# A change to a kernel

A Trainium2 kernel in Tile for eight cores. Each change is traced through the code before it is run; then its result is given, and at the end why.

## The inputs

From the reference program:

~~~python
D_MODEL = 1024
BATCH = 1
SEQ = 1024
DEPTH = 1
D_SSM = 1024
D_ATTN = 1024
D_MIX = D_SSM + D_ATTN
SSM_HEAD_DIM = 64
SSM_HEADS = D_SSM // SSM_HEAD_DIM
SSM_GROUPS = 2
SSM_HPG = SSM_HEADS // SSM_GROUPS
D_STATE = 128
D_CONV = 5
CHUNK = 128
CONV_CH = D_SSM + 2 * SSM_GROUPS * D_STATE
ATTN_HEAD_DIM = 64
ATTN_HEADS = D_ATTN // ATTN_HEAD_DIM
KV_HEADS = 4
Q_PER_KV = ATTN_HEADS // KV_HEADS
WINDOW = 128
BLK = 128
NUM_BUCKETS = 32
MAX_DISTANCE = 128
MAX_EXACT = 8
EPS = 1e-6
NEG_INF = -1e30
PROJ_SIZES = [
    D_SSM,
    CONV_CH,
    2 * SSM_HEADS,
    ATTN_HEADS * ATTN_HEAD_DIM,
    KV_HEADS * ATTN_HEAD_DIM,
    KV_HEADS * ATTN_HEAD_DIM,
    D_ATTN,
]
D_PROJ = int(sum(PROJ_SIZES))
PROJ_SPLITS = [int(s) for s in np.cumsum(PROJ_SIZES)[:-1]]
kernel_name = "hymba_ssd_swa_bidir_layer"
_drawn_inputs = setup_float32
def setup_float32(seed: int = 0) -> dict:
    key = jax.random.key(0)
    ks = jax.random.split(key, 16)
    f32 = jnp.float32
    x = jax.random.normal(ks[0], (BATCH, SEQ, D_MODEL), f32)
    norm_in_g = 1.0 + 0.02 * jax.random.normal(ks[1], (D_MODEL,), f32)
    w_in = jax.random.normal(ks[2], (D_MODEL, D_PROJ), f32) * D_MODEL ** -0.5
    conv_w = jax.random.normal(ks[3], (D_CONV, CONV_CH), f32) * D_CONV ** -0.5
    conv_b = 0.02 * jax.random.normal(ks[4], (CONV_CH,), f32)
    dt0 = jnp.exp(jax.random.uniform(ks[5], (2, SSM_HEADS), f32,
                                     math.log(1e-3), math.log(1e-1)))
    dt_bias = dt0 + jnp.log(-jnp.expm1(-dt0))
    a_log = jnp.log(jax.random.uniform(ks[6], (2, SSM_HEADS), f32, 1.0, 16.0))
    d_skip = 1.0 + 0.1 * jax.random.normal(ks[7], (SSM_HEADS,), f32)
    ssd_norm_g = 1.0 + 0.02 * jax.random.normal(ks[8], (D_SSM,), f32)
    rel_bias = 0.1 * jax.random.normal(ks[9], (NUM_BUCKETS, ATTN_HEADS), f32)
    sink = 0.5 * jax.random.normal(ks[10], (ATTN_HEADS,), f32)
    attn_norm_g = 1.0 + 0.02 * jax.random.normal(ks[11], (D_ATTN,), f32)
    w_out = jax.random.normal(ks[12], (DEPTH, D_MIX, D_MODEL), f32) * D_MIX ** -0.5
    final_norm_g = 1.0 + 0.02 * jax.random.normal(ks[13], (D_MODEL,), f32)
    return {"x": x, "norm_in_g": norm_in_g, "w_in": w_in, "conv_w": conv_w,
            "conv_b": conv_b, "dt_bias": dt_bias, "a_log": a_log, "d_skip": d_skip,
            "ssd_norm_g": ssd_norm_g, "rel_bias": rel_bias, "sink": sink,
            "attn_norm_g": attn_norm_g, "w_out": w_out, "final_norm_g": final_norm_g}
def setup_float32(seed=0):
    import zlib
    import numpy as np
    out = dict(_drawn_inputs(seed))
    spreads = {}
    factors = {'conv_b': 3.514,
     'ssd_norm_g': 6.181,
     'sink': 8.0,
     'attn_norm_g': 5.653,
     'final_norm_g': 2.738}
    for name, (base, spread) in spreads.items():
        noise = np.random.default_rng([zlib.crc32(name.encode()), seed]).standard_normal(out[name].shape)
        drawn = base * np.exp(spread * noise) if base else spread * noise
        out[name] = __import__('jax').numpy.asarray(drawn.astype(out[name].dtype))
    for name, factor in factors.items():
        out[name] = (out[name] * factor).astype(out[name].dtype)
    return out
def setup_inputs():
    return {k: jnp.asarray(v).astype(jnp.bfloat16) for k, v in setup_float32(0).items()}
~~~

## The kernel

This version passes the check below. Parts that the changes do not touch are left out, as marked.

~~~python
import math
import numpy as np
import ml_dtypes
from concourse import mybir
import concourse.bass as bass
from concourse.replica_groups import get_cc_xor_peer_info
BF = mybir.dt.bfloat16
F32 = mybir.dt.float32
ACT = mybir.ActivationFunctionType
ALU = mybir.AluOpType
AX = mybir.AxisListType
ET = mybir.EngineType
GROUPS = [list(range(8))]
EPS = 1e-6
_dbg = None
def dump(name, ap):
    if _dbg is not None:
        _dbg(name, ap)
def input_shard_spec():
    return {"x": (None, ("core_a", "core_b", "hbm"), None)}
def _consts():
    t = np.arange(128)
# ... lines 23 to 42 left out
def kernel(tc, ins, outs):
    nc = tc.nc
    out = outs[0]
    V, S, P, T = nc.vector, nc.scalar, nc.gpsimd, nc.tensor
    cst_d = nc.inline_tensor(_consts(), name="cst_tab")
    vd = nc.dram_tensor("vd_scratch", [16, 512], BF)
# ... lines 49 to 51 left out
    def peer(logical, node, x):
        q = get_cc_xor_peer_info(logical, x, node_id_4=node)
        return dict(pid=q.peer_pid, routing_id=q.peer_routing_id, dma_engine_mask=q.peer_dma_mask)
    def ndma(logical, node, x):
        return bin(peer(logical, node, x)["dma_engine_mask"]).count("1")
    def ring_send(cc, recv, to_next, to_prev):
        for arm in tc.SwitchCoreId([ET.Pool], n=256):
            r = arm.logical % 8
            if r < 7:
                cc.remote_dma(to_next[0], to_next[1], remote_sem=recv, **peer(arm.logical, arm.node_id_4, r ^ (r + 1)))
            if r > 0:
                cc.remote_dma(to_prev[0], to_prev[1], remote_sem=recv, **peer(arm.logical, arm.node_id_4, r ^ (r - 1)))
    def ring_wait(cc, recv, acquire):
        for arm in tc.SwitchCoreId([ET.Pool], n=256):
            r = arm.logical % 8
            n = 0
            for o in (r - 1, r + 1):
                if 0 <= o < 8:
                    n += ndma(arm.logical ^ r ^ o, arm.node_id_4, r ^ o)
            cc.wait_inc(recv, n, acquire=acquire)
    with tc.sbuf_pool(name="sb", bufs=1) as sb, tc.psum_pool(name="ps", bufs=1) as ps, \
            tc.manual_schedule(engines={ET.PE, ET.DVE, ET.Activation, ET.Pool, ET.SP}):
        SHARE = {"every": "dg", "Wo0": "Wbc", "Wo1": "Wxs0", "Wo2": "Wxs1", "Wo3": "Wq0", "Sf": "af", "Sb": "ab",
                 "snd2": "Wkv", "yd": "E", "oat": "xhn",
                 "zs": "gin", "mine": "xn1", "res": "Wz0", "fin": "Wz1", "car": "Wkv", "carb": "xhn2", "gfin": "xs", "gas": "xn1", "th0": "xpre", "th1": "Wq1"}
        def st(shape, dt, name):
            return sb.tile(shape, dt, name=name, tag=SHARE.get(name, name))
        def pa(name, shape=(128, 512), dt=F32):
            return ps.tile(list(shape), dt, name=name, tag="A", bufs=6)
        def pt(name, shape=(128, 1024), dt=BF):
            return ps.tile(list(shape), dt, name=name, tag="T", bufs=2)
        def evac(out_ap, in_ap, eng):
            if eng == "V":
                V.tensor_copy(out=out_ap, in_=in_ap)
            else:
                S.activation(out_ap, in_ap, ACT.Copy)
        def after(inst, dep, why):
            tc.add_manual_dep(inst.ins, dep.ins.name,
                              mybir.DependencyInfo(mybir.DependencyClass.Sync, mybir.DependencyReason.DATA), reason=why)
        chain = []
        def big(eng, **kw):
            d = eng.dma_start(**kw)
            if len(chain) >= 4:
                after(d, chain[-4], "load window")
            chain.append(d)
            return d
        def wload(name, c0, n):
            t = st([128, 8, n], BF, name)
            for hh in range(4):
                big(nc.sync, out=t[:, hh * 2:(hh + 1) * 2, :],
                    in_=w_in[hh * 256:(hh + 1) * 256, c0:c0 + n].rearrange("(k p) c -> p k c", p=128))
            return t
        cst = st([128, 768], BF, "cst")
        oht = st([33, 512], BF, "oht")
        rb = st([33, 16], BF, "rb")
        cwr = st([6, 1536], BF, "cwr")
        cbr = st([1, 1024], BF, "cbr")
        gro = st([1, 1024], BF, "gro")
        gsm = st([16, 128], BF, "gsm")
        small = st([128, 96], BF, "small")
        cst32 = st([128, 4], F32, "cst32")
        P.memset(cst32[:, 0:1], EPS)
        P.memset(cst32[:, 1:2], 1.0)
        P.memset(cst32[:, 2:3], 4.0 * EPS)
        P.memset(cst32[:, 3:4], -0.5)
        NHALF = cst32[:, 3:4]
        P.memset(rb[:], 1.0)
        one_r = st([1, 128], BF, "one_r")
        P.memset(one_r[:], 1.0)
        EPSC = cst32[:, 0:1]
        ONE32 = cst32[:, 1:2]
        xh = st([4, 1024], BF, "xh")
        V.memset(xh[:], 0.0)
        knb = st([128, 2, 512], BF, "knb")
        V.memset(knb[:], 0.0)
        X1 = st([128, 1024], BF, "x1")
        nc.sync.dma_start(out=X1[:], in_=x[0, :, :])
        nc.scalar.dma_start(out=gro[:], in_=ins["norm_in_g"][:].unsqueeze(0))
        nc.sync.dma_start(out=cst[:], in_=cst_d[:, 0:768])
        S.preload_act_table_set("natural_log_exp_and_others")
        nc.scalar.dma_start(out=cwr[0:5, :], in_=ins["conv_w"][:, :])
        nc.scalar.dma_start(out=cwr[5:6, :], in_=ins["conv_b"][:].unsqueeze(0))
        I = cst[:, 0:128]
        ULE = cst[:, 128:256]
        UGE = cst[:, 256:384]
        SGT = cst[:, 384:512]
        SLT = cst[:, 512:640]
        ONES = cst[:, 640:768]
        Wkv = wload("Wkv", 3616, 512)
        Wbc = wload("Wbc", 2048, 544)
        nc.sync.dma_start(out=oht[:], in_=cst_d[0:33, 768:1280])
        nc.sync.dma_start(out=rb[0:32, :], in_=ins["rel_bias"][:, :])
        nc.sync.dma_start(out=small[:, 32:64], in_=ins["a_log"][:, :].flatten().partition_broadcast(128))
        nc.sync.dma_start(out=small[:, 0:32], in_=ins["dt_bias"][:, :].flatten().partition_broadcast(128))
        nc.sync.dma_start(out=cbr[:], in_=ins["conv_b"][0:1024].unsqueeze(0))
        Wxs = [wload("Wxs0", 1024, 512)]
        nc.sync.dma_start(out=small[:, 64:80], in_=ins["d_skip"][:].partition_broadcast(128))
        nc.sync.dma_start(out=small[:, 80:96], in_=ins["sink"][:].partition_broadcast(128))
        nc.sync.dma_start(out=gsm[0:8, :], in_=ins["ssd_norm_g"][:].rearrange("(k p) -> k p", p=128))
        nc.sync.dma_start(out=gsm[8:16, :], in_=ins["attn_norm_g"][:].rearrange("(k p) -> k p", p=128))
        Wxs.append(wload("Wxs1", 1536, 512))
        Wq = [wload("Wq0", 2592, 512)]
        biasT = st([128, 16, 384], BF, "biasT")
        kpad = st([128, 3, 4, 128], BF, "kpad")
        negA = st([128, 32], F32, "negA")
        def rstd_of(dst, ss, n):
            S.activation(dst, ss, ACT.Ln, scale=1.0 / n, bias=EPSC)
            S.activation(dst, dst, ACT.Exp, scale=-0.5)
        junk = st([128, 1024], BF, "junk")
        def normed(src, n, tag):
            ss = st([n, 1], F32, "ss" + tag)
            rs = st([n, 1], F32, "rs" + tag)
            S.activation(junk[0:n, :], src[:], ACT.Square, accum_out=ss[:])
            S.activation(rs[:], ss[:], ACT.Ln, scale=1.0 / 1024, bias=EPSC[0:n])
            S.activation(rs[:], rs[:], ACT.Exp, scale=-0.5)
            return rs
        gin = st([128, 1024], BF, "gin")
        gbs = []
        for i in range(2):
            gb = pa("gb")
            T.matmul(gb[:], one_r[:], gro[:, i * 512:(i + 1) * 512], start=True, stop=True)
            gbs.append(gb)
        for i in range(2):
            evac(gin[:, i * 512:(i + 1) * 512], gbs[i][:], "V")
        rs1 = normed(X1, 128, "1")
        xn1 = st([128, 1024], BF, "xn1")
        V.tensor_tensor(out=xn1[:], in0=X1[:], in1=gin[:], op=ALU.mult)
        cps = pa("cps", (128, 72))
        for t in range(12):
            T.matmul(cps[:, t * 6:(t + 1) * 6], cwr[:, t * 128:(t + 1) * 128], cst[0:6, 0:6], start=True, stop=True)
        cw = st([128, 12, 6], F32, "cw")
        V.tensor_copy(out=cw[:].rearrange("p a b -> p (a b)"), in_=cps[:])
        V.tensor_scalar(out=xn1[:], in0=xn1[:], scalar1=rs1[:], scalar2=None, op0=ALU.mult)
        warm = pa("warm")
        for i in range(3):
            T.matmul(warm[:], I, cst[:, 0:512], start=True, stop=True)
        dg = st([128, 12, 5, 128], BF, "dg")
        def diag(t, eng):
            if eng == "P":
                P.tensor_tensor(out=dg[:, t, :, :], in0=I.unsqueeze(1).to_broadcast([128, 5, 128]),
                                in1=cw[:, t, 0:5].unsqueeze(2).to_broadcast([128, 5, 128]), op=ALU.mult)
                return
            for k in range(5):
                if eng == "V":
                    V.tensor_scalar(out=dg[:, t, k, :], in0=I, scalar1=cw[:, t, k:k + 1], scalar2=None, op0=ALU.mult)
                else:
                    S.activation(dg[:, t, k, :], I, ACT.Copy, scale=cw[:, t, k:k + 1])
        OWN = slice(2, 130)
        HAL = slice(0, 132)
        edge = st([128, 2], F32, "edge")
        for arm in tc.SwitchCoreId([ET.Pool], n=256):
            r = arm.logical % 8
            P.memset(edge[:, 0:1], 1e30 if r == 0 else 0.0)
            P.memset(edge[:, 1:2], 1e30 if r == 7 else 0.0)
        hT = st([128, 8, 132], BF, "hT")
        rcv = st([128, 8, 264], BF, "rcv")
        cm = tc.collective(replica_groups=GROUPS, shared_outs=[xh[:], knb[:], rcv[:]], sems=3)
        cc = cm.__enter__()
        xrecv, krecv, recv = cc.sems
        ring_send(cc, xrecv, (xh[0:2, :], X1[126:128, :]), (xh[2:4, :], X1[0:2, :]))
        ring_wait(cc, xrecv, [xh[:]])
        for t in (10, 11):
            diag(t, "P")
        tp1 = pt("tpx1")
        for k in range(8):
            T.transpose(tp1[:, k * 128:(k + 1) * 128], xn1[:, k * 128:(k + 1) * 128], I)
        tpv = tp1[:].rearrange("p (k s) -> p k s", k=8)
        xhn = st([4, 1024], BF, "xhn")
        rsh = normed(xh, 4, "h")
        evac(hT[:, 0:4, 2:130], tpv[:, 0:4, :], "V")
        evac(hT[:, 4:8, 2:130], tpv[:, 4:8, :], "S")
        V.tensor_tensor(out=xhn[:], in0=xh[:], in1=gin[0:4, :], op=ALU.mult)
        V.tensor_scalar(out=xhn[:], in0=xhn[:], scalar1=rsh[:], scalar2=None, op0=ALU.mult)
        kvs = st([128, 512], BF, "kvs")
        kp = pa("kp", (128, 256))
        for hf in range(2):
            for k in range(8):
                T.matmul(kp[:, hf * 128:(hf + 1) * 128], Wkv[:, k, hf * 128:(hf + 1) * 128], hT[:, k, OWN], start=(k == 0), stop=(k == 7))
        evac(kvs[:, 0:256], kp[:], "S")
        vp = pa("vp", (128, 256))
        for k in range(8):
            T.matmul(vp[:], hT[:, k, OWN], Wkv[:, k, 256:512], start=(k == 0), stop=(k == 7))
        evac(kvs[:, 256:512], vp[:], "S")
        for t in (0, 1, 2, 3):
            diag(t, "P")
        ring_send(cc, krecv, (knb[:, 0, :], kvs[:]), (knb[:, 1, :], kvs[:]))
        P.memset(kpad[:], 0.0)
        S.activation(negA[:], small[:, 32:64], ACT.Exp)
        tph = pt("tph", (128, 32))
        for k in range(8):
            T.transpose(tph[:, k * 4:(k + 1) * 4], xhn[:, k * 128:(k + 1) * 128], I[0:4, 0:4])
        tphv = tph[:].rearrange("p (k s) -> p k s", k=8)
        evac(hT[:, :, 0:2], tphv[:, :, 0:2], "V")
        evac(hT[:, :, 130:132], tphv[:, :, 2:4], "V")
        vps = pa("vps", (16, 512))
        T.matmul(vps[:], rb[:], oht[:], start=True, stop=True)
        vsb = st([16, 512], BF, "vsb")
        dps = pa("dps", (128, 32))
        for k in range(8):
            T.matmul(dps[:], hT[:, k, OWN], Wbc[:, k, 512:544], start=(k == 0), stop=(k == 7))
        u = st([128, 32], F32, "u")
        V.tensor_tensor(out=u[:], in0=dps[:], in1=small[:, 0:32], op=ALU.add)
        nu = st([128, 32], F32, "nu")
        V.scalar_tensor_tensor(out=nu[:], in0=u[:], scalar=-1.0, in1=u[:], op0=ALU.mult, op1=ALU.min)
        eu = st([128, 32], F32, "eu")
        S.activation(eu[:], nu[:], ACT.Exp)
        lu = st([128, 32], F32, "lu")
        S.activation(lu[:], eu[:], ACT.Ln, bias=ONE32)
        diag(4, "S")
        diag(8, "V")
        dt = st([128, 32], F32, "dt")
        V.scalar_tensor_tensor(out=dt[:], in0=u[:], scalar=0.0, in1=lu[:], op0=ALU.max, op1=ALU.add)
        a = st([128, 32], BF, "a")
        V.scalar_tensor_tensor(out=a[:], in0=dt[:], scalar=-1.0, in1=negA[:], op0=ALU.mult, op1=ALU.mult)
        V.tensor_scalar(out=vsb[:], in0=vps[:], scalar1=-1.0, scalar2=None, op0=ALU.mult)
        xpre = st([128, 12, 132], BF, "xpre")
        def proj_pre(tiles, wt, c0, eng):
            pp = pa("pp_pre", (128, 3 * 132))
            n = len(tiles)
            for i, t in enumerate(tiles):
                for k in range(8):
                    T.matmul(pp[:, i * 132:(i + 1) * 132], wt[:, k, c0 + i * 128:c0 + (i + 1) * 128], hT[:, k, HAL],
                             start=(k == 0), stop=(k == 7))
            evac(xpre[:, tiles[0]:tiles[0] + n, :].rearrange("p a b -> p (a b)"), pp[:, 0:n * 132], eng)
        bc = st([128, 4, 128], BF, "bc")
        def conv_bc(i):
            pc = pa("pc", (128, 128))
            for k in range(5):
                T.matmul(pc[:], dg[:, 8 + i, k, :], xpre[:, 8 + i, k:k + 128], start=(k == 0), stop=(k == 4))
            S.activation(bc[:, i, :], pc[:], ACT.Silu, bias=cw[:, 8 + i, 5:6])
        xs = st([128, 1024], BF, "xs")
        def conv_xs(hf):
            pc = pa("pcx")
            T.matmul(pc[:], ONES[0:1, :], cbr[:, hf * 512:(hf + 1) * 512], start=True, stop=False)
            for t in range(4):
                for k in range(5):
                    T.matmul(pc[:, t * 128:(t + 1) * 128], xpre[:, hf * 4 + t, k:k + 128], dg[:, hf * 4 + t, k, :],
                             start=False, stop=(k == 4 and t == 3))
            S.activation(xs[:, hf * 512:(hf + 1) * 512], pc[:], ACT.Silu)
        proj_pre([8, 9], Wbc, 0, "V")
        diag(9, "V")
        proj_pre([10, 11], Wbc, 256, "V")
        cps2 = pa("cps2", (128, 96))
        T.matmul(cps2[:, 0:16], ULE, a[:, 0:16], start=True, stop=True)
        T.matmul(cps2[:, 16:32], UGE, a[:, 16:32], start=True, stop=True)
        T.matmul(cps2[:, 32:64], ONES, a[:], start=True, stop=True)
        T.matmul(cps2[:, 64:80], SGT, a[:, 0:16], start=True, stop=True)
        T.matmul(cps2[:, 80:96], SLT, a[:, 16:32], start=True, stop=True)
        ecs = st([128, 96], F32, "ecs")
        S.activation(ecs[:], cps2[:], ACT.Exp)
        S.preload_act_table_set("silu_and_others")
        af = st([128, 16, 128], BF, "af")
        ab = st([128, 16, 128], BF, "ab")
        def bc128(o, c, m, q, eng):
            hs = slice(q * 8, (q + 1) * 8)
            eng.tensor_tensor(out=o[:, hs, :], in0=a[:, c + q * 8:c + (q + 1) * 8].unsqueeze(2).to_broadcast([128, 8, 128]),
                              in1=m.unsqueeze(1).to_broadcast([128, 8, 128]), op=ALU.mult)
        wd = st([128, 32], F32, "wd")
        bc128(ab, 16, UGE, 0, V)
        V.tensor_tensor(out=wd[:], in0=dt[:], in1=ecs[:, 64:96], op=ALU.mult)
# ... lines 312 to 316 left out
        P.tensor_copy(out=shi, in_=cdv)
        P.tensor_tensor(out=slo, in0=cdv, in1=shi, op=ALU.subtract)
        for t in (5, 6, 7):
            diag(t, "P")
        bc128(af, 0, ULE, 1, P)
        for i in range(4):
            conv_bc(i)
        proj_pre([0, 1, 2], Wxs[0], 0, "V")
        proj_pre([3], Wxs[0], 384, "S")
        proj_pre([4, 5, 6], Wxs[1], 0, "V")
        proj_pre([7], Wxs[1], 384, "S")
        cbp = pa("cbp", (128, 256))
        for g in range(2):
            T.matmul(cbp[:, g * 128:(g + 1) * 128], bc[:, g, :], bc[:, 2 + g, :], start=True, stop=True)
        gps = pa("gps", (128, 16))
        T.matmul(gps[:], gsm[:], cst[0:16, 0:16], start=True, stop=True)
        gcol = st([128, 16], F32, "gcol")
        tpb = pt("tpb", (128, 256))
        for g in range(2):
            T.transpose(tpb[:, g * 128:(g + 1) * 128], bc[:, g, :], I)
        Bsn = st([128, 2, 128], BF, "Bsn")
        V.tensor_copy(out=Bsn[:].rearrange("p a b -> p (a b)"), in_=tpb[:])
        cbf = st([128, 2, 128], BF, "cbf")
        cbb = st([128, 2, 128], BF, "cbb")
        cbv = cbp[:].rearrange("p (g l) -> p g l", g=2)
        V.tensor_tensor(out=cbf[:], in0=cbv, in1=ULE.unsqueeze(1).to_broadcast([128, 2, 128]), op=ALU.mult)
        V.tensor_tensor(out=cbb[:], in0=cbv, in1=UGE.unsqueeze(1).to_broadcast([128, 2, 128]), op=ALU.mult)
        V.tensor_copy(out=gcol[:], in_=gps[:])
# ... lines 345 to 357 left out
        Xbd = st([128, 16, 64], BF, "Xbd")
        def xmul(o, w, c, g, eng):
            hs = slice(g * 8, (g + 1) * 8)
            eng.tensor_tensor(out=o[:, hs, :], in0=xs3[:, hs, :],
                              in1=w[:, c + g * 8:c + (g + 1) * 8].unsqueeze(2).to_broadcast([128, 8, 64]), op=ALU.mult)
        def state(g):
            for di, Xd in ((0, Xfd), (1, Xbd)):
                sp = pa("sp")
                T.matmul(sp[:], Bsn[:, g, :], Xd[:, g * 8:(g + 1) * 8, :].rearrange("p a b -> p (a b)"), start=True, stop=True)
                evac(snd[:, g * 4:(g + 1) * 4, di * 128:(di + 1) * 128], sp[:].rearrange("p (d f) -> p d f", d=4), "VS"[di])
# ... lines 368 to 370 left out
        zs = st([128, 1024], BF, "zs")
        gas = st([128, 1024], BF, "gas")
# ... lines 373 to 376 left out
        QP = {}
        def qproj(hf):
            QP[hf] = qp = pa("qp")
            for j in range(4):
                for k in range(8):
                    T.matmul(qp[:, j * 128:(j + 1) * 128], Wq[hf][:, k, j * 128:(j + 1) * 128], hT[:, k, OWN], start=(k == 0), stop=(k == 7))
        def q_evac(hf):
            qv = QP[hf][:].rearrange("p (a m s) -> p a m s", a=2, m=2)
            for e in range(2):
                for aa in range(2):
                    o_ = qT[aa * 64:(aa + 1) * 64, hf * 4 + e * 2:hf * 4 + e * 2 + 2, :]
                    i_ = qv[e * 64:(e + 1) * 64, aa]
                    if hf == 0:
                        V.tensor_scalar(out=o_, in0=i_, scalar1=-0.125, scalar2=None, op0=ALU.mult)
                    else:
                        S.activation(o_, i_, ACT.Copy, scale=-0.125)
        qproj(0)
        xmul(Xf, dt, 0, 0, P)
        xmul(Xb, dt, 16, 0, P)
        xmul(xsD, small, 64, 0, P)
        state(1)
        q_evac(0)
        inc = cc.remote_dma_broadcast_einops(rcv[:], snd[:], remote_sem=recv, rearrange="R p S f -> S p R f")
        ring_wait(cc, krecv, [knb[:]])
        cc.wait_inc(recv, inc, acquire=[rcv[:]])
        cm.__exit__(None, None, None)
        rdec = st([128, 8, 4], F32, "rdec")
        P.tensor_tensor(out=rdec[:, :, 0:2], in0=rcv[:, :, 256:258], in1=rcv[:, :, 260:262], op=ALU.add)
        P.tensor_tensor(out=rdec[:, ::-1, 2:4], in0=rcv[:, :, 258:260], in1=rcv[:, :, 262:264], op=ALU.add)
        S.preload_act_table_set("exp_and_others")
        E = st([128, 16, 128], BF, "E")
        def e_block(q):
            gp = pa("gp")
            T.matmul(gp[:], SGT, af[:, q * 4:(q + 1) * 4, :].rearrange("p a b -> p (a b)"), start=True, stop=False)
            T.matmul(gp[:], SLT, ab[:, q * 4:(q + 1) * 4, :].rearrange("p a b -> p (a b)"), start=False, stop=True)
            S.activation(E[:, q * 4:(q + 1) * 4, :].rearrange("p a b -> p (a b)"), gp[:], ACT.Exp)
        Sf = st([128, 16, 128], BF, "Sf")
        Sb = st([128, 16, 128], BF, "Sb")
        def s_mul(g):
            hs = slice(g * 8, (g + 1) * 8)
            V.tensor_tensor(out=Sf[:, hs, :], in0=E[:, hs, :], in1=cbf[:, g, :].unsqueeze(1).to_broadcast([128, 8, 128]), op=ALU.mult)
            V.tensor_tensor(out=Sb[:, hs, :], in0=E[:, hs, :], in1=cbb[:, g, :].unsqueeze(1).to_broadcast([128, 8, 128]), op=ALU.mult)
        snd2 = st([128, 8, 256], BF, "snd2")
        V.memset(snd2[:, 0, 0:128], 0.0)
        V.memset(snd2[:, 7, 128:256], 0.0)
        ctmp = st([128, 128], F32, "ctmp")
        def scan_f():
            for c in range(7):
                inc_ = rcv[:, c, 0:128]
                nxt = snd2[:, c + 1, 0:128]
                if c == 0:
                    P.tensor_copy(out=nxt, in_=inc_)
                    continue
                P.tensor_tensor(out=ctmp[:].rearrange("p (h d) -> p h d", h=2), in0=snd2[:, c, 0:128].rearrange("p (h d) -> p h d", h=2),
                                in1=rdec[:, c, 0:2].unsqueeze(2).to_broadcast([128, 2, 64]), op=ALU.mult)
                P.tensor_tensor(out=nxt, in0=ctmp[:], in1=inc_, op=ALU.add)
        def scan_b(lo, hi):
            for c in range(lo, hi):
                inc_ = rcv[:, 7 - c, 128:256]
                if c == 0:
                    V.tensor_copy(out=snd2[:, 6, 128:256], in_=inc_)
                    continue
                for h in range(2):
                    hs = slice(128 + h * 64, 192 + h * 64)
                    V.scalar_tensor_tensor(out=snd2[:, 6 - c, hs], in0=snd2[:, 7 - c, hs], scalar=rdec[:, c, 2 + h:3 + h],
                                           in1=rcv[:, 7 - c, hs], op0=ALU.mult, op1=ALU.add)
        for b, src in ((1, kvs[:, 0:256]), (0, knb[:, 0, 0:256]), (2, knb[:, 1, 0:256])):
            sv = src.rearrange("p (h s) -> p h s", h=2)
            V.tensor_copy(out=kpad[0:64, b, 0::2, :], in_=sv[0:64])
            V.tensor_copy(out=kpad[64:128, b, 1::2, :], in_=sv[64:128])
        vvb = [knb[:, 0, 256:512], kvs[:, 256:512], knb[:, 1, 256:512]]
        yd = st([128, 1024], F32, "yd")
        yps, yos = {}, {}
# ... lines 450 to 452 left out
        def y_diag(g):
            yps[g] = yp = pa("yp")
            T.matmul(yp[:], I, xsD[:, g * 8:(g + 1) * 8, :].rearrange("p a b -> p (a b)"), start=True, stop=False)
            for h in range(8):
                T.matmul(yp[:, h * 64:(h + 1) * 64], Sf[:, g * 8 + h, :], Xf[:, g * 8 + h, :], start=False, stop=False)
                T.matmul(yp[:, h * 64:(h + 1) * 64], Sb[:, g * 8 + h, :], Xb[:, g * 8 + h, :], start=False, stop=False)
        rcv2 = st([128, 8, 256], BF, "rcv2")
        r2v = rcv2[:].rearrange("p c (d f) -> p c d f", d=2)
        def a2a2():
            with tc.collective(replica_groups=GROUPS, shared_outs=[rcv2[:]], sems=1) as cc:
                (recv,) = cc.sems
                inc = cc.remote_dma_broadcast_einops(rcv2[:], snd2[:], remote_sem=recv, rearrange="R p S f -> S p R f")
                xmul(Xf, dt, 0, 1, P)
                xmul(Xb, dt, 16, 1, P)
                xmul(xsD, small, 64, 1, P)
                cc.wait_inc(recv, inc, acquire=[rcv2[:]])
        scan_f()
        every32 = st([128, 4096], F32, "every")
        qproj(1)
        q_evac(1)
        Wo = []
        for i in range(4):
            t = st([128, 4, 1024], BF, f"Wo{i}")
            r0 = i * 512
            for hh in range(4):
                big(nc.sync, out=t[:, hh:hh + 1, :], in_=w_out[0, r0 + hh * 128:r0 + (hh + 1) * 128, :].rearrange("(k p) c -> p k c", p=128))
            Wo.append(t)
        gfin = st([128, 1024], BF, "gfin")
        nc.sync.dma_start(out=gfin[:], in_=ins["final_norm_g"][:].partition_broadcast(128))
        nsk = st([128, 16], F32, "nsk")
        V.tensor_scalar(out=nsk[:], in0=small[:, 80:96], scalar1=-1.0, scalar2=None, op0=ALU.mult)
# ... lines 484 to 491 left out
        SP, LG, PB, PT_, OP = {}, {}, {}, {}, {}
        def hid(i):
            hf, j, aa = heads[i]
            return hf * 8 + aa * 4 + j
        def a_scores(i):
            hf, j, aa = heads[i]
            h = hid(i)
            SP[i] = pa("sps", (128, 384))
            T.matmul(SP[i][:].rearrange("p (b s) -> p b s", b=3), qT[:, hf * 4 + (j % 2) * 2 + j // 2, :], kpad[:, :, hf * 2 + aa, :],
                     start=True, stop=True)
            LG[i] = sb.tile([128, 384], F32, name="lg", tag="lg", bufs=3)
            V.tensor_tensor_reduce(out=LG[i][:], in0=SP[i][:], in1=biasT[:, h, ::-1], scale=1.0, scalar=nsk[:, h:h + 1],
                                   op0=ALU.add, op1=ALU.min, accum_out=nm[:, h:h + 1])
        rd = st([128, 16], F32, "rd")
        ES = {}
        def a_exp(i):
            h = hid(i)
            PB[i] = sb.tile([128, 384], BF, name="pb", tag="pb", bufs=4)
            S.activation(PB[i][:], LG[i][:], ACT.Exp, bias=nm[:, h:h + 1], scale=-1.0, accum_out=den[:, h:h + 1])
            if i % 8 == 7:
                hs = slice(hid(i) // 8 * 8, hid(i) // 8 * 8 + 8)
                es = st([128, 8], F32, f"es{i // 8}")
                V.tensor_tensor(out=es[:], in0=nm[:, hs], in1=nsk[:, hs], op=ALU.subtract)
                S.activation(es[:], es[:], ACT.Exp)
                ES[i // 8] = es
        def es_fin(q):
            hs = slice(hid(q * 8 + 7) // 8 * 8, hid(q * 8 + 7) // 8 * 8 + 8)
            es = ES[q]
            V.tensor_tensor(out=es[:], in0=es[:], in1=den[:, hs], op=ALU.add)
            V.reciprocal(out=rd[:, hs], in_=es[:])
        def a_tr(i):
            tpp = pt("tpp", (128, 384))
            for b in range(3):
                T.transpose(tpp[:, b * 128:(b + 1) * 128], PB[i][:, b * 128:(b + 1) * 128], I)
            PT_[i] = sb.tile([128, 384], BF, name="pT", tag="pT", bufs=4)
            evac(PT_[i][:], tpp[:], "VSV"[i % 3])
# ... lines 528 to 540 left out
        def y_off(g):
            for di in range(2):
                yos[g, di] = yo = pa("yo")
                T.matmul(yo[:].rearrange("p (c f) -> p c f", c=4), bc[:, 2 + g, :], r2v[:, g * 4:(g + 1) * 4, di, :], start=True, stop=True)
        YT = {}
        def y_scale(g):
            tmp = []
            for di in range(2):
                tt = st([128, 8, 64], BF, f"yt{g}{di}")
                V.tensor_tensor(out=tt[:], in0=yos[g, di][:].rearrange("p (h d) -> p h d", h=8),
                                in1=ecs[:, di * 16 + g * 8:di * 16 + g * 8 + 8].unsqueeze(2).to_broadcast([128, 8, 64]), op=ALU.mult)
                tmp.append(tt[:].rearrange("p a b -> p (a b)"))
            YT[g] = tmp
        def y_sum(g):
            y_diag(g)
            for di in range(2):
                T.matmul(yps[g][:], I, YT[g][di], start=False, stop=(di == 1))
        def y_mul(g):
            sl = slice(g * 512, (g + 1) * 512)
            S.activation(yd[:, sl], yps[g][:], ACT.Copy)
            P.tensor_tensor(out=ys[:, sl], in0=yd[:, sl], in1=zs[:, sl], op=ALU.mult)
        ssa = st([128, 2], F32, "ssa")
        ya = oat[:].rearrange("p a b -> p (a b)")
        GP, TH = {}, {}
        def g_mm(i, ks):
            W = (Wz + Wga)[i]
            if ks == 0:
                GP[i] = pa("gap")
            for k in range(ks * 4, ks * 4 + 4):
                T.matmul(GP[i][:], hT[:, k, OWN], W[:, k, :], start=(k == 0), stop=(k == 7))
        def g_tanh(i):
            TH[i] = st([128, 512], F32, f"th{i % 2}")
            S.activation(TH[i][:], GP[i][:], ACT.Tanh, scale=0.5)
        def g_silu2(i):
            dst = (zs, gas)[i // 2]
            V.scalar_tensor_tensor(out=dst[:, i % 2 * 512:(i % 2 + 1) * 512], in0=TH[i][:], scalar=1.0, in1=GP[i][:], op0=ALU.add, op1=ALU.mult)
        def a_gate(hf):
            sl = slice(hf * 512, (hf + 1) * 512)
            V.tensor_tensor(out=ya[:, sl], in0=ya[:, sl], in1=gas[:, sl], op=ALU.mult)
            S.activation(junk[:, sl], ya[:, sl], ACT.Square, accum_out=ssa[:, hf:hf + 1])
        def y_gate(g):
            sl = slice(g * 512, (g + 1) * 512)
            S.activation(junk[:, sl], ys[:, sl], ACT.Square, accum_out=sss[:, g:g + 1])
            P.tensor_scalar(out=rs_[:, g:g + 1], in0=sss[:, g:g + 1], scalar1=1.0 / 512, scalar2=4.0 * EPS, op0=ALU.mult, op1=ALU.add)
            P.tensor_tensor(out=rs_[:, g:g + 1], in0=rs_[:, g:g + 1], in1=NHALF, op=ALU.pow)
            P.tensor_tensor(out=ys[:, sl], in0=ys[:, sl], in1=rs_[:, g:g + 1].to_broadcast([128, 512]), op=ALU.mult)
        yT = [st([128, 8, 128], BF, f"yT{i}") for i in range(2)]
        oacc, aacc = [], []
        res = st([128, 1024], F32, "res")
        def o_tr(which, y, ks, engs):
# ... lines 591 to 595 left out
            for e in engs:
                if e == "S":
                    S.activation(yT[which][:, k, :], tv[:, k, :], ACT.Copy, scale=gcol[:, which * 8 + k:which * 8 + k + 1])
                    k += 1
                else:
                    V.tensor_tensor(out=yT[which][:, k:k + e, :], in0=tv[:, k:k + e, :],
                                    in1=gcol[:, which * 8 + k:which * 8 + k + e].unsqueeze(2).to_broadcast([128, e, 128]), op=ALU.mult)
                    k += e
        def o_x():
            oacc.extend([pa("oacc0"), pa("oacc1")])
            for i in range(2):
                T.matmul(oacc[i][:], I, X1[:, i * 512:(i + 1) * 512], start=True, stop=False)
        def o_mm(i, ks):
            for k in ks:
                T.matmul(oacc[i][:], yT[0][:, k, :], Wo[k // 4][:, k % 4, i * 512:(i + 1) * 512], start=False, stop=(k == 7))
        def o_res(i):
            S.activation(res[:, i * 512:(i + 1) * 512], oacc[i][:], ACT.Copy)
        def a_mm(i, ks):
            if not aacc:
                aacc.extend([pa("aacc0"), pa("aacc1")])
            for k in ks:
                T.matmul(aacc[i][:], yT[1][:, k, :], Wo[2 + k // 4][:, k % 4, i * 512:(i + 1) * 512], start=(k == 0), stop=(k == 7))
        L1, L2, L3 = 1, 3, 5
        fill = {}
        def at(i, f, *a):
            fill.setdefault(i, []).append(lambda: f(*a))
        at(0, e_block, 0)
        at(0, e_block, 1)
        at(1, scan_b, 0, 4)
        at(1, e_block, 2)
        at(2, scan_b, 4, 7)
        at(1, e_block, 3)
        at(2, a2a2)
        at(2, lambda: P.memset(every32[:], 0.0))
        at(3, s_mul, 0)
        at(5, s_mul, 1)
        at(9, es_fin, 0)
        at(17, es_fin, 1)
        for i, u in enumerate((2, 4, 6, 10)):
# ... lines 635 to 648 left out
        at(15, y_gate, 1)
        at(15, o_tr, 1, ya, range(0, 4), (4,))
        at(16, o_tr, 0, ys, range(0, 4), (4,))
        at(17, o_x)
        at(17, o_mm, 0, range(0, 4))
        at(17, o_tr, 0, ys, range(4, 8), (4,))
        at(18, o_mm, 1, range(0, 4))
        at(19, o_mm, 0, range(4, 8))
        at(20, o_mm, 1, range(4, 8))
        at(20, a_mm, 0, range(4))
        at(20, a_mm, 1, range(4))
        at(20, o_res, 0)
        at(20, o_res, 1)
        for i in range(16 + L3):
            if i < 16:
# ... lines 664 to 680 left out
        V.tensor_tensor(out=ra[:], in0=ssa[:, 0:1], in1=ssa[:, 1:2], op=ALU.add)
# ... lines 682 to 685 left out
        fin = st([128, 1024], F32, "fin")
        mine = st([128, 1024], BF, "mine")
        HV = [slice(0, 512), slice(512, 1024)]
# ... lines 689 to 692 left out
        V.tensor_scalar(out=fr[:], in0=fs[:, 0:1], scalar1=1.0 / 1024, scalar2=EPS, op0=ALU.mult, op1=ALU.add)
# ... lines 694 to 698 left out
        V.tensor_scalar(out=mine[:, HV[0]], in0=t32[:, HV[0]], scalar1=fr[:], scalar2=None, op0=ALU.mult)
# ... lines 700 to 702 left out
        with tc.collective(replica_groups=GROUPS, shared_outs=[every], sems=4) as cc:
            sems = cc.sems
            for arm in tc.SwitchCoreId([ET.Pool], n=256):
                r = arm.logical % 8
                if r == 0:
                    cc.wait_entry_barrier(synchronizes=[every])
                    continue
                for c in range(4):
                    cc.remote_dma(every[:, c, r, :], mine[:, c * 256:(c + 1) * 256], remote_sem=sems[c], **peer(arm.logical, arm.node_id_4, r))
            nc.sync.dma_start(out=outr[:, :, 0, :], in_=mine[:].rearrange("p (c f) -> p c f", c=4))
            for c in range(4):
                for arm in tc.SwitchCoreId([ET.Pool], n=256):
                    if arm.logical % 8 == 0:
                        total = sum(ndma(arm.logical ^ k, arm.node_id_4, k) for k in range(1, 8))
                        cc.wait_inc(sems[c], total, acquire=[every[:, c]])
                nc.sync.dma_start(out=outr[:, c, 1:8, :], in_=every[:, c, 1:8, :])
~~~

## The check

Each version is built for the chip and then run in the instruction-level simulator with its race detector on. The run must end, and the outputs must be finite and agree with the reference within bounds. A version can fail by a data race, a semaphore race, a deadlock, NaN or inf, wrong values, a read of memory that it has not written, or a refusal by the build. The simulator fills memory that was never written with NaN and refuses most reads of bytes that still belong to an earlier tile. Tile gives a tile its slot at its first write; tiles of one tag take their slots in the order in which the code first writes them, while other ready work may be reordered; a deadlock over slots is found when the kernel is built.

## Change 1, to the kernel above

~~~diff
--- before.py
+++ after.py
@@ -73,7 +73,7 @@
             tc.manual_schedule(engines={ET.PE, ET.DVE, ET.Activation, ET.Pool, ET.SP}):
         SHARE = {"every": "dg", "Wo0": "Wbc", "Wo1": "Wxs0", "Wo2": "Wxs1", "Wo3": "Wq0", "Sf": "af", "Sb": "ab",
                  "snd2": "Wkv", "yd": "E", "oat": "xhn",
-                 "zs": "gin", "mine": "xn1", "res": "Wz0", "fin": "Wz1", "car": "Wkv", "carb": "xhn2", "gfin": "xs", "gas": "xn1", "th0": "xpre", "th1": "Wq1"}
+                 "mine": "xn1", "res": "Wz0", "fin": "Wz1", "car": "Wkv", "carb": "xhn2", "gfin": "xs", "gas": "xn1", "th0": "xpre", "th1": "Wq1"}
         def st(shape, dt, name):
             return sb.tile(shape, dt, name=name, tag=SHARE.get(name, name))
         def pa(name, shape=(128, 512), dt=F32):
@@ -106,7 +106,7 @@
         rb = st([33, 16], BF, "rb")
         cwr = st([6, 1536], BF, "cwr")
         cbr = st([1, 1024], BF, "cbr")
-        gro = st([1, 1024], BF, "gro")
+        gin = st([8, 128], BF, "gin")
         gsm = st([16, 128], BF, "gsm")
         small = st([128, 96], BF, "small")
         cst32 = st([128, 4], F32, "cst32")
@@ -116,8 +116,6 @@
         P.memset(cst32[:, 3:4], -0.5)
         NHALF = cst32[:, 3:4]
         P.memset(rb[:], 1.0)
-        one_r = st([1, 128], BF, "one_r")
-        P.memset(one_r[:], 1.0)
         EPSC = cst32[:, 0:1]
         ONE32 = cst32[:, 1:2]
         xh = st([4, 1024], BF, "xh")
@@ -126,23 +124,23 @@
         V.memset(knb[:], 0.0)
         X1 = st([128, 1024], BF, "x1")
         nc.sync.dma_start(out=X1[:], in_=x[0, :, :])
-        nc.scalar.dma_start(out=gro[:], in_=ins["norm_in_g"][:].unsqueeze(0))
+        nc.scalar.dma_start(out=gin[:], in_=ins["norm_in_g"][:].rearrange("(k p) -> k p", p=128))
         nc.sync.dma_start(out=cst[:], in_=cst_d[:, 0:768])
-        S.preload_act_table_set("natural_log_exp_and_others")
         nc.scalar.dma_start(out=cwr[0:5, :], in_=ins["conv_w"][:, :])
         nc.scalar.dma_start(out=cwr[5:6, :], in_=ins["conv_b"][:].unsqueeze(0))
+        S.preload_act_table_set("natural_log_exp_and_others")
         I = cst[:, 0:128]
         ULE = cst[:, 128:256]
         UGE = cst[:, 256:384]
         SGT = cst[:, 384:512]
         SLT = cst[:, 512:640]
         ONES = cst[:, 640:768]
+        Wbc = wload("Wbc", 2048, 544)
+        nc.sync.dma_start(out=small[:, 32:64], in_=ins["a_log"][:, :].flatten().partition_broadcast(128))
+        nc.sync.dma_start(out=small[:, 0:32], in_=ins["dt_bias"][:, :].flatten().partition_broadcast(128))
         Wkv = wload("Wkv", 3616, 512)
-        Wbc = wload("Wbc", 2048, 544)
         nc.sync.dma_start(out=oht[:], in_=cst_d[0:33, 768:1280])
         nc.sync.dma_start(out=rb[0:32, :], in_=ins["rel_bias"][:, :])
-        nc.sync.dma_start(out=small[:, 32:64], in_=ins["a_log"][:, :].flatten().partition_broadcast(128))
-        nc.sync.dma_start(out=small[:, 0:32], in_=ins["dt_bias"][:, :].flatten().partition_broadcast(128))
         nc.sync.dma_start(out=cbr[:], in_=ins["conv_b"][0:1024].unsqueeze(0))
         Wxs = [wload("Wxs0", 1024, 512)]
         nc.sync.dma_start(out=small[:, 64:80], in_=ins["d_skip"][:].partition_broadcast(128))
@@ -153,6 +151,7 @@
         Wq = [wload("Wq0", 2592, 512)]
         biasT = st([128, 16, 384], BF, "biasT")
         kpad = st([128, 3, 4, 128], BF, "kpad")
+        V.memset(kpad[:], 0.0)
         negA = st([128, 32], F32, "negA")
         def rstd_of(dst, ss, n):
             S.activation(dst, ss, ACT.Ln, scale=1.0 / n, bias=EPSC)
@@ -165,26 +164,31 @@
             S.activation(rs[:], ss[:], ACT.Ln, scale=1.0 / 1024, bias=EPSC[0:n])
             S.activation(rs[:], rs[:], ACT.Exp, scale=-0.5)
             return rs
-        gin = st([128, 1024], BF, "gin")
-        gbs = []
+        ss1 = st([128, 2], F32, "ss1")
+        rs1 = st([128, 1], F32, "rs1")
+        S.activation(junk[:, 0:512], X1[:, 0:512], ACT.Square, accum_out=ss1[:, 0:1])
+        V.tensor_tensor_reduce(out=junk[:, 512:1024], in0=X1[:, 512:1024], in1=X1[:, 512:1024], scale=1.0, scalar=0.0,
+                               op0=ALU.mult, op1=ALU.add, accum_out=ss1[:, 1:2])
+        V.tensor_scalar(out=ss1[:, 1:2], in0=ss1[:, 1:2], scalar1=1.0 / 1024, scalar2=EPS, op0=ALU.mult, op1=ALU.add)
+        S.activation(rs1[:], ss1[:, 0:1], ACT.Ln, scale=1.0 / 1024, bias=ss1[:, 1:2])
+        S.activation(rs1[:], rs1[:], ACT.Exp, scale=-0.5)
+        xn1 = st([128, 1024], BF, "xn1")
         for i in range(2):
-            gb = pa("gb")
-            T.matmul(gb[:], one_r[:], gro[:, i * 512:(i + 1) * 512], start=True, stop=True)
-            gbs.append(gb)
+            V.tensor_scalar(out=xn1[:, i * 512:(i + 1) * 512], in0=X1[:, i * 512:(i + 1) * 512], scalar1=rs1[:], scalar2=None, op0=ALU.mult)
+        warm = pa("warm")
         for i in range(2):
-            evac(gin[:, i * 512:(i + 1) * 512], gbs[i][:], "V")
-        rs1 = normed(X1, 128, "1")
-        xn1 = st([128, 1024], BF, "xn1")
-        V.tensor_tensor(out=xn1[:], in0=X1[:], in1=gin[:], op=ALU.mult)
+            T.matmul(warm[:], I, cst[:, 0:512], start=True, stop=True)
+        gip = pa("gip", (128, 8))
+        T.matmul(gip[:], gin[:], cst[0:8, 0:8], start=True, stop=True)
+        gI = st([128, 8], F32, "gI")
+        V.tensor_copy(out=gI[:], in_=gip[:])
+        tp1 = pt("tpx1")
+        for k in range(8):
+            T.transpose(tp1[:, k * 128:(k + 1) * 128], xn1[:, k * 128:(k + 1) * 128], I)
         cps = pa("cps", (128, 72))
         for t in range(12):
             T.matmul(cps[:, t * 6:(t + 1) * 6], cwr[:, t * 128:(t + 1) * 128], cst[0:6, 0:6], start=True, stop=True)
         cw = st([128, 12, 6], F32, "cw")
-        V.tensor_copy(out=cw[:].rearrange("p a b -> p (a b)"), in_=cps[:])
-        V.tensor_scalar(out=xn1[:], in0=xn1[:], scalar1=rs1[:], scalar2=None, op0=ALU.mult)
-        warm = pa("warm")
-        for i in range(3):
-            T.matmul(warm[:], I, cst[:, 0:512], start=True, stop=True)
         dg = st([128, 12, 5, 128], BF, "dg")
         def diag(t, eng):
             if eng == "P":
@@ -210,45 +214,26 @@
         xrecv, krecv, recv = cc.sems
         ring_send(cc, xrecv, (xh[0:2, :], X1[126:128, :]), (xh[2:4, :], X1[0:2, :]))
         ring_wait(cc, xrecv, [xh[:]])
+        tpv = tp1[:].rearrange("p (k s) -> p k s", k=8)
+        V.tensor_tensor(out=hT[:, 0:5, 2:130], in0=tpv[:, 0:5, :], in1=gI[:, 0:5].unsqueeze(2).to_broadcast([128, 5, 128]), op=ALU.mult)
+        for k in range(5, 8):
+            S.activation(hT[:, k, 2:130], tpv[:, k, :], ACT.Copy, scale=gI[:, k:k + 1])
+        V.tensor_copy(out=cw[:].rearrange("p a b -> p (a b)"), in_=cps[:])
         for t in (10, 11):
             diag(t, "P")
-        tp1 = pt("tpx1")
-        for k in range(8):
-            T.transpose(tp1[:, k * 128:(k + 1) * 128], xn1[:, k * 128:(k + 1) * 128], I)
-        tpv = tp1[:].rearrange("p (k s) -> p k s", k=8)
         xhn = st([4, 1024], BF, "xhn")
         rsh = normed(xh, 4, "h")
-        evac(hT[:, 0:4, 2:130], tpv[:, 0:4, :], "V")
-        evac(hT[:, 4:8, 2:130], tpv[:, 4:8, :], "S")
-        V.tensor_tensor(out=xhn[:], in0=xh[:], in1=gin[0:4, :], op=ALU.mult)
-        V.tensor_scalar(out=xhn[:], in0=xhn[:], scalar1=rsh[:], scalar2=None, op0=ALU.mult)
-        kvs = st([128, 512], BF, "kvs")
-        kp = pa("kp", (128, 256))
-        for hf in range(2):
-            for k in range(8):
-                T.matmul(kp[:, hf * 128:(hf + 1) * 128], Wkv[:, k, hf * 128:(hf + 1) * 128], hT[:, k, OWN], start=(k == 0), stop=(k == 7))
-        evac(kvs[:, 0:256], kp[:], "S")
-        vp = pa("vp", (128, 256))
+        V.tensor_scalar(out=xhn[:], in0=xh[:], scalar1=rsh[:], scalar2=None, op0=ALU.mult)
+        S.activation(negA[:], small[:, 32:64], ACT.Exp)
+        dps = pa("dps", (128, 32))
         for k in range(8):
-            T.matmul(vp[:], hT[:, k, OWN], Wkv[:, k, 256:512], start=(k == 0), stop=(k == 7))
-        evac(kvs[:, 256:512], vp[:], "S")
-        for t in (0, 1, 2, 3):
-            diag(t, "P")
-        ring_send(cc, krecv, (knb[:, 0, :], kvs[:]), (knb[:, 1, :], kvs[:]))
-        P.memset(kpad[:], 0.0)
-        S.activation(negA[:], small[:, 32:64], ACT.Exp)
+            T.matmul(dps[:], hT[:, k, OWN], Wbc[:, k, 512:544], start=(k == 0), stop=(k == 7))
         tph = pt("tph", (128, 32))
         for k in range(8):
             T.transpose(tph[:, k * 4:(k + 1) * 4], xhn[:, k * 128:(k + 1) * 128], I[0:4, 0:4])
         tphv = tph[:].rearrange("p (k s) -> p k s", k=8)
-        evac(hT[:, :, 0:2], tphv[:, :, 0:2], "V")
-        evac(hT[:, :, 130:132], tphv[:, :, 2:4], "V")
-        vps = pa("vps", (16, 512))
-        T.matmul(vps[:], rb[:], oht[:], start=True, stop=True)
-        vsb = st([16, 512], BF, "vsb")
-        dps = pa("dps", (128, 32))
-        for k in range(8):
-            T.matmul(dps[:], hT[:, k, OWN], Wbc[:, k, 512:544], start=(k == 0), stop=(k == 7))
+        for c0, c1, d0 in ((0, 2, 0), (2, 4, 130)):
+            V.tensor_tensor(out=hT[:, :, d0:d0 + 2], in0=tphv[:, :, c0:c1], in1=gI[:].unsqueeze(2).to_broadcast([128, 8, 2]), op=ALU.mult)
         u = st([128, 32], F32, "u")
         V.tensor_tensor(out=u[:], in0=dps[:], in1=small[:, 0:32], op=ALU.add)
         nu = st([128, 32], F32, "nu")
@@ -257,13 +242,11 @@
         S.activation(eu[:], nu[:], ACT.Exp)
         lu = st([128, 32], F32, "lu")
         S.activation(lu[:], eu[:], ACT.Ln, bias=ONE32)
-        diag(4, "S")
         diag(8, "V")
         dt = st([128, 32], F32, "dt")
         V.scalar_tensor_tensor(out=dt[:], in0=u[:], scalar=0.0, in1=lu[:], op0=ALU.max, op1=ALU.add)
         a = st([128, 32], BF, "a")
         V.scalar_tensor_tensor(out=a[:], in0=dt[:], scalar=-1.0, in1=negA[:], op0=ALU.mult, op1=ALU.mult)
-        V.tensor_scalar(out=vsb[:], in0=vps[:], scalar1=-1.0, scalar2=None, op0=ALU.mult)
         xpre = st([128, 12, 132], BF, "xpre")
         def proj_pre(tiles, wt, c0, eng):
             pp = pa("pp_pre", (128, 3 * 132))
@@ -291,6 +274,20 @@
         proj_pre([8, 9], Wbc, 0, "V")
         diag(9, "V")
         proj_pre([10, 11], Wbc, 256, "V")
+        kvs = st([128, 512], BF, "kvs")
+        kp = pa("kp", (128, 256))
+        for hf in range(2):
+            for k in range(8):
+                T.matmul(kp[:, hf * 128:(hf + 1) * 128], Wkv[:, k, hf * 128:(hf + 1) * 128], hT[:, k, OWN], start=(k == 0), stop=(k == 7))
+        evac(kvs[:, 0:256], kp[:], "S")
+        vp = pa("vp", (128, 256))
+        for k in range(8):
+            T.matmul(vp[:], hT[:, k, OWN], Wkv[:, k, 256:512], start=(k == 0), stop=(k == 7))
+        evac(kvs[:, 256:512], vp[:], "S")
+        diag(4, "V")
+        for t in (0, 1, 2, 3):
+            diag(t, "P")
+        ring_send(cc, krecv, (knb[:, 0, :], kvs[:]), (knb[:, 1, :], kvs[:]))
         cps2 = pa("cps2", (128, 96))
         T.matmul(cps2[:, 0:16], ULE, a[:, 0:16], start=True, stop=True)
         T.matmul(cps2[:, 16:32], UGE, a[:, 16:32], start=True, stop=True)
@@ -321,6 +318,10 @@
         bc128(af, 0, ULE, 1, P)
         for i in range(4):
             conv_bc(i)
+        vps = pa("vps", (16, 512))
+        T.matmul(vps[:], rb[:], oht[:], start=True, stop=True)
+        vsb = st([16, 512], BF, "vsb")
+        V.tensor_scalar(out=vsb[:], in0=vps[:], scalar1=-1.0, scalar2=None, op0=ALU.mult)
         proj_pre([0, 1, 2], Wxs[0], 0, "V")
         proj_pre([3], Wxs[0], 384, "S")
         proj_pre([4, 5, 6], Wxs[1], 0, "V")
@@ -386,18 +387,19 @@
                 for aa in range(2):
                     o_ = qT[aa * 64:(aa + 1) * 64, hf * 4 + e * 2:hf * 4 + e * 2 + 2, :]
                     i_ = qv[e * 64:(e + 1) * 64, aa]
-                    if hf == 0:
-                        V.tensor_scalar(out=o_, in0=i_, scalar1=-0.125, scalar2=None, op0=ALU.mult)
-                    else:
-                        S.activation(o_, i_, ACT.Copy, scale=-0.125)
+                    S.activation(o_, i_, ACT.Copy, scale=-0.125)
         qproj(0)
+        ring_wait(cc, krecv, [knb[:]])
+        for b, src in ((1, kvs[:, 0:256]), (0, knb[:, 0, 0:256]), (2, knb[:, 1, 0:256])):
+            sv = src.rearrange("p (h s) -> p h s", h=2)
+            P.tensor_copy(out=kpad[0:64, b, 0::2, :], in_=sv[0:64])
+            P.tensor_copy(out=kpad[64:128, b, 1::2, :], in_=sv[64:128])
         xmul(Xf, dt, 0, 0, P)
         xmul(Xb, dt, 16, 0, P)
         xmul(xsD, small, 64, 0, P)
+        q_evac(0)
         state(1)
-        q_evac(0)
         inc = cc.remote_dma_broadcast_einops(rcv[:], snd[:], remote_sem=recv, rearrange="R p S f -> S p R f")
-        ring_wait(cc, krecv, [knb[:]])
         cc.wait_inc(recv, inc, acquire=[rcv[:]])
         cm.__exit__(None, None, None)
         rdec = st([128, 8, 4], F32, "rdec")
@@ -412,10 +414,10 @@
             S.activation(E[:, q * 4:(q + 1) * 4, :].rearrange("p a b -> p (a b)"), gp[:], ACT.Exp)
         Sf = st([128, 16, 128], BF, "Sf")
         Sb = st([128, 16, 128], BF, "Sb")
-        def s_mul(g):
+        def s_mul(g, eng):
             hs = slice(g * 8, (g + 1) * 8)
-            V.tensor_tensor(out=Sf[:, hs, :], in0=E[:, hs, :], in1=cbf[:, g, :].unsqueeze(1).to_broadcast([128, 8, 128]), op=ALU.mult)
-            V.tensor_tensor(out=Sb[:, hs, :], in0=E[:, hs, :], in1=cbb[:, g, :].unsqueeze(1).to_broadcast([128, 8, 128]), op=ALU.mult)
+            eng.tensor_tensor(out=Sf[:, hs, :], in0=E[:, hs, :], in1=cbf[:, g, :].unsqueeze(1).to_broadcast([128, 8, 128]), op=ALU.mult)
+            eng.tensor_tensor(out=Sb[:, hs, :], in0=E[:, hs, :], in1=cbb[:, g, :].unsqueeze(1).to_broadcast([128, 8, 128]), op=ALU.mult)
         snd2 = st([128, 8, 256], BF, "snd2")
         V.memset(snd2[:, 0, 0:128], 0.0)
         V.memset(snd2[:, 7, 128:256], 0.0)
@@ -440,10 +442,6 @@
                     hs = slice(128 + h * 64, 192 + h * 64)
                     V.scalar_tensor_tensor(out=snd2[:, 6 - c, hs], in0=snd2[:, 7 - c, hs], scalar=rdec[:, c, 2 + h:3 + h],
                                            in1=rcv[:, 7 - c, hs], op0=ALU.mult, op1=ALU.add)
-        for b, src in ((1, kvs[:, 0:256]), (0, knb[:, 0, 0:256]), (2, knb[:, 1, 0:256])):
-            sv = src.rearrange("p (h s) -> p h s", h=2)
-            V.tensor_copy(out=kpad[0:64, b, 0::2, :], in_=sv[0:64])
-            V.tensor_copy(out=kpad[64:128, b, 1::2, :], in_=sv[64:128])
         vvb = [knb[:, 0, 256:512], kvs[:, 256:512], knb[:, 1, 256:512]]
         yd = st([128, 1024], F32, "yd")
         yps, yos = {}, {}
@@ -465,6 +463,7 @@
                 xmul(Xf, dt, 0, 1, P)
                 xmul(Xb, dt, 16, 1, P)
                 xmul(xsD, small, 64, 1, P)
+                s_mul(1, P)
                 cc.wait_inc(recv, inc, acquire=[rcv2[:]])
         scan_f()
         every32 = st([128, 4096], F32, "every")
@@ -601,15 +600,15 @@
                     V.tensor_tensor(out=yT[which][:, k:k + e, :], in0=tv[:, k:k + e, :],
                                     in1=gcol[:, which * 8 + k:which * 8 + k + e].unsqueeze(2).to_broadcast([128, e, 128]), op=ALU.mult)
                     k += e
-        def o_x():
-            oacc.extend([pa("oacc0"), pa("oacc1")])
-            for i in range(2):
-                T.matmul(oacc[i][:], I, X1[:, i * 512:(i + 1) * 512], start=True, stop=False)
         def o_mm(i, ks):
+            if not oacc:
+                oacc.extend([pa("oacc0"), pa("oacc1")])
             for k in ks:
-                T.matmul(oacc[i][:], yT[0][:, k, :], Wo[k // 4][:, k % 4, i * 512:(i + 1) * 512], start=False, stop=(k == 7))
+                T.matmul(oacc[i][:], yT[0][:, k, :], Wo[k // 4][:, k % 4, i * 512:(i + 1) * 512], start=(k == 0), stop=(k == 7))
         def o_res(i):
-            S.activation(res[:, i * 512:(i + 1) * 512], oacc[i][:], ACT.Copy)
+            sl = slice(i * 512, (i + 1) * 512)
+            S.activation(res[:, sl], oacc[i][:], ACT.Copy)
+            P.tensor_tensor(out=res[:, sl], in0=res[:, sl], in1=X1[:, sl], op=ALU.add)
         def a_mm(i, ks):
             if not aacc:
                 aacc.extend([pa("aacc0"), pa("aacc1")])
@@ -626,9 +625,7 @@
         at(2, scan_b, 4, 7)
         at(1, e_block, 3)
         at(2, a2a2)
-        at(2, lambda: P.memset(every32[:], 0.0))
-        at(3, s_mul, 0)
-        at(5, s_mul, 1)
+        at(3, s_mul, 0, V)
         at(9, es_fin, 0)
         at(17, es_fin, 1)
         for i, u in enumerate((2, 4, 6, 10)):
@@ -649,7 +646,6 @@
         at(15, y_gate, 1)
         at(15, o_tr, 1, ya, range(0, 4), (4,))
         at(16, o_tr, 0, ys, range(0, 4), (4,))
-        at(17, o_x)
         at(17, o_mm, 0, range(0, 4))
         at(17, o_tr, 0, ys, range(4, 8), (4,))
         at(18, o_mm, 1, range(0, 4))
@@ -657,6 +653,7 @@
         at(20, o_mm, 1, range(4, 8))
         at(20, a_mm, 0, range(4))
         at(20, a_mm, 1, range(4))
+        at(18, lambda: P.memset(every32[:], 0.0))
         at(20, o_res, 0)
         at(20, o_res, 1)
         for i in range(16 + L3):
~~~

### Trace

1. The hunks in order.
   - `SHARE` loses `"zs": "gin"`.
   - `gro` [1,1024] becomes `gin` [8,128], and `one_r` and its memset go.
   - `norm_in_g` is loaded as 8 rows, and the ACT table preload moves behind the `cwr` loads.
   - `Wbc`, `a_log` and `dt_bias` load before `Wkv`.
   - `V.memset(kpad)` moves up and replaces the Pool one.
   - The norm of X1 is split over ACT and DVE (`ss1`), without the gain. New `gip` (tag A) and `gI`; `tp1` transposes move up; `cw` copy moves down.
   - The evacuation to `hT` multiplies by `gI`, and `xhn` loses the gain.
   - k/v projection, its diags and `ring_send` on krecv move behind `proj_pre([10, 11])`; diag(4) goes from ACT to DVE.
   - `vps`/`vsb` move behind `conv_bc`.
   - `q_evac(0)` runs on ACT before `state(1)`; `ring_wait` on krecv and the kpad copies move up, the copies to Pool.
   - `s_mul(1)` goes to Pool inside `a2a2`.
   - `o_x` goes, `o_mm` starts at k=0, and `o_res` adds X1 on Pool.
   - The `every32` memset moves from 2 to 18.

2. Does the new gain layout match hT? `rearrange("(k p) -> k p", p=128)` gives gin[k,p] = g[128k+p]. `T.matmul(gip[:], gin[:], cst[0:8, 0:8])` has K=8, M=128, N=8 against the identity `I`'s corner, so gI[p,k] = g[128k+p]. Transpose k puts features 128k..128k+127 on the partitions of `tpv[:, k]`. DVE scales k=0..4 and ACT scales k=5,6,7 by `gI[:, k:k + 1]`: all eight blocks, columns 2..129. For k=7 the features are 896..1023. The halo columns 0:2 and 130:132 take `tphv` columns 0:2 and 2:4 times `gI`, so they get the gain once as well.

3. Is the split norm the same number? Column 0 of `ss1` is the sum of squares over 0:512. Column 1 is the DVE sum over 512:1024, then s1/1024+EPS. `ACT.Ln` with `scale=1.0 / 1024, bias=ss1[:, 1:2]` gives ln((s0+s1)/1024+EPS), and exp(-0.5·) is the rstd. `accum_out` is F32, and initial value 0.0 with op1=add is a sum. Both DVE inputs are the same SBUF slice, hence in one quadrant, so the Trainium skill's hang for two SBUF inputs in different quadrants (VectorE page) does not arise. The two engines write disjoint halves of `junk`. The later `normed(xh, 4, "h")` uses names ssh and rsh, so `ss1` has no double.

4. Who writes each new or moved read? `gin` is filled by the ACT-queue DMA before `gip`. `cw` is written by `V.tensor_copy` just before `diag(10, "P")`, and no diag is traced earlier. `cps` is written before that copy. `small[:, 32:64]` is loaded before the `negA` Exp. `xhn` is written whole, from `xh` and `rsh`, before its transposes. Lines partly left out might name old `gin` or `one_r`; nothing printed does.

5. Could PSUM slots run out? Tag A has six: warm, gip, cps, dps are first written in that order, and cps is read before dps's first write. Then two pp_pre, kp, vp and cps2 follow, each evacuated close to its write. `vps` is read by the `vsb` op directly after its matmul. `qp`'s last reads are now traced before the two `sp` tiles of `state(1)`. Tag T holds tp1 and tph only. All engines keep trace order, and every reader stands before the write that needs its slot: no cycle here. DVE and ACT both read bank tp1, a pair that would collide if simultaneous; Tile orders same-bank accesses of two engines within a tensor.

6. Does vsb's move outrun its reader? The bias staging from `vsb` through `vd` to `biasT` is in omitted lines. The printed order only shows `vsb` written after the conv_bc loop; nothing printed reads it earlier.

7. Shared SBUF tags. snd2 takes Wkv's slot with `V.memset(snd2[:, 0, 0:128], 0.0)`; the last Wkv reads are vp's, traced far earlier even after their move. gas takes xn1, whose last reads are the early transposes. zs has its own 2 KiB; the old gin slot of 2048 B shrinks to 256, and gro (2048 B) and one_r (256 B) vanish, while gI and ss1 add little. Space falls.

8. Load order: each `big` waits for `chain[-4]`. With Wbc first, the fifth (Wkv quarter 0) waits for Wbc quarter 0. Those waits point backwards only.

9. Ring semaphores. Pool order is send x, wait x, diags, send k, more work, wait k, broadcast, wait recv. Can wait k block a neighbour? A neighbour's send k stands after its wait x, and the matching send x stands ahead of every wait x. So the order is acyclic over r=0..7. For r=3, wait k sums the masks of senders 2 and 4; r=0 counts only 1, r=7 only 6. krecv gets no increments from other sends, and `recv` has only the broadcast's, so moving the wait mixes nothing.

10. kpad. `V.memset(kpad[:], 0.0)` precedes six Pool copies. Blocks 0 and 2 read knb after `ring_wait(cc, krecv, [knb[:]])`; block 1 reads kvs from ACT. Slots `0::2` on partitions 0:64 and `1::2` on 64:128 are as before, and the remainder stays zero. Does Pool reach PSUM? No: knb, kvs and kpad are SBUF. On r=0, knb[:,0] keeps the DVE zeros. The copies read kvs, written by ACT, and knb, written by DVE and the remote DMAs, so no Q7 core reads another's output.

11. `q_evac(0)` on ACT reads PSUM partitions e*64 and writes aa*64, the scale -0.125 and indices unchanged. Copy works in the silu set, since the Trainium skill's ScalarE page has copy as filler in every set. The moved preload still precedes the first Square.

12. `s_mul(1, P)`: E blocks 2 and 3 (heads 8..15) come from `e_block` at 1, before `a2a2` at 2. It first writes Sf and Sb in the af and ab slots; their last readers are the same e_blocks. Heads 0..7 follow on DVE at 3, a disjoint range. yd takes E's slot at y_mul, traced after both `s_mul` calls, and its first write waits for E's readers on both engines. Operands are SBUF. No semaphore in `a2a2` changes: the multiply sits between send and wait.

13. oacc: `o_mm(0, range(0, 4))` at 17 starts at k=0; `o_mm(0, range(4, 8))` at 19 continues with start False and stops at k=7. oacc1 does this at 18 and 20. Each tile owns its bank, so a start clears nobody else's bits. Its second slot is taken later than before. yT[0] k=0..3 come at 16 and k=4..7 at 17.

14. res: does X1 enter exactly once? The identity matmul is gone and Pool adds `X1[:, sl]` in place after ACT's copy, in F32. X1 has its own tag, so it is intact. Both halves run at 20, before the final lines that presumably read res (partly left out). The operands are SBUF.

15. every32: the loop is range(21), so key 18 is within it. The memset is now the slot's first write, and dg's last readers (conv matmuls) are long past. Do remote writes on core 0 overtake it? The final collective names `shared_outs=[every]` and is traced after the loop, with `wait_entry_barrier(synchronizes=[every])` on r=0. The memset is thus an earlier access of the shared output, which readiness must follow. xh has the same relation, its DVE memset standing before its `cm.__enter__()`.

16. Weighing: no certain fault emerges. The riskiest new access is Pool's read of knb inside the open collective, closed by `ring_wait(cc, krecv, [knb[:]])` directly ahead. Residual risk lies in the float `scalar=0.0` of the reduce, the late every32 memset and unseen lines. The forecast is that the version passes.

Verdict before the run: it passes the check (chance of passing: 85 in 100).

### Result

The version passed the check.

## Why change 1 passed

A near version read memory that it had not written, or went out of bounds:

~~~text
concourse.bass_interp.WorkerFailure: Worker process crashed during simulation: 2 (exit code 1), 6 (exit code 1)
Worker 2 raised RuntimeError: Attempt to read data for sbuf tensor cw_205 (id: 31) accessed memory that's uninitialized
(The other workers' errors are in this exception's `raised`, and on stderr.)
~~~

From that version to this one:

~~~diff
--- before.py
+++ after.py
@@ -215,6 +215,4 @@
         ring_send(cc, xrecv, (xh[0:2, :], X1[126:128, :]), (xh[2:4, :], X1[0:2, :]))
         ring_wait(cc, xrecv, [xh[:]])
-        for t in (10, 11):
-            diag(t, "P")
         tpv = tp1[:].rearrange("p (k s) -> p k s", k=8)
         V.tensor_tensor(out=hT[:, 0:5, 2:130], in0=tpv[:, 0:5, :], in1=gI[:, 0:5].unsqueeze(2).to_broadcast([128, 5, 128]), op=ALU.mult)
@@ -222,4 +220,6 @@
             S.activation(hT[:, k, 2:130], tpv[:, k, :], ACT.Copy, scale=gI[:, k:k + 1])
         V.tensor_copy(out=cw[:].rearrange("p a b -> p (a b)"), in_=cps[:])
+        for t in (10, 11):
+            diag(t, "P")
         xhn = st([4, 1024], BF, "xhn")
         rsh = normed(xh, 4, "h")
~~~

The change moves the only writer of `cw`, `V.tensor_copy(out=cw[:]...`, from before the collective to after the `hT` evacuation. Its first readers are `diag(10, "P")` and `diag(11, "P")`, where Pool reads `cw[:, t, 0:5]`. The version holds because the loop `for t in (10, 11)` now stands directly behind that copy. Tile builds a read-after-write dependency from accesses in the order traced, so Pool waits for the DVE copy.

In the near version the same loop stood right after `ring_wait(cc, xrecv, [xh[:]])`, ahead of the copy. A reader traced before the only writer gets no dependency on it. At most the later write waits for the read. Both versions issue the copy after the evacuation, so only the loop's place differs. The message matches: worker 2 raised "Attempt to read data for sbuf tensor cw_205 (id: 31) accessed memory that's uninitialized". It names the tensor but not the reading instruction. The Pool `diag` is the reader: its loop is all that moves between the two versions, and with the loop behind the copy the run passes. The announced wait on `xrecv` could not help, since it counts the neighbours' arrivals and not the DVE copy into `cw`. That the buffer had not been written when it was read comes from the message. The tracing rule is Tile's dependency tracking.

On a chip. No chip run of this version is shown, and a pass in the simulator leaves that open.

The trace in hindsight. Step 4 decided it: it placed the `cw` copy before `diag(10, "P")`, though step 16 called the knb read the riskiest. False steps follow.

Step 5: "Tag T holds tp1 and tph only" is wrong, since `tpb` and `tpp` also come from `pt`. "cps is read before dps's first write" holds only in traced order: DVE reads cps, PE writes dps, and the six slots keep them apart.

Step 9: "Pool order is send x, wait x" does not hold on every core. `ring_wait` calls `cc.wait_inc` without `block_collective`, which itself holds no engine; later accesses to the acquired buffers wait.

Steps 6, 14 and 15 rested partly on left-out lines or a guess: the bias staging, the readers of `res`, and the `every32` memset against remote writes. The pass settles them, and the reduce's `scalar=0.0`, for the simulator only.

To carry over. When a change moves the only write of a tile, such as the copy out of PSUM into `cw`, list every reader on every engine and check that each is still traced after that write.
